# A change to a kernel

A Trainium2 kernel in raw Bass. Each change is traced through the code before it is run; then its result is given, and at the end why.

## The inputs

From the reference program:

~~~python
D_MODEL = 1024
BATCH = 1
SEQ = 512
DEPTH = 2
MEM_LEN = 256
ROPE_THETA = 10000.0
EPS = 1e-6
Q_BLOCK = 128
MAX_POS_OFFSET = 4096
DIFF_HEADS = 8
DIFF_HEAD_DIM = 64
DIFF_V_DIM = 2 * DIFF_HEAD_DIM
DIFF_QK_W = DIFF_HEADS * 2 * DIFF_HEAD_DIM
DIFF_V_W = DIFF_HEADS * DIFF_V_DIM
MLA_HEADS = 8
MLA_Q_LORA = 384
MLA_KV_LORA = 256
MLA_NOPE_DIM = 64
MLA_ROPE_DIM = 32
MLA_V_DIM = 64
MLA_QK_DIM = MLA_NOPE_DIM + MLA_ROPE_DIM
MLA_V_W = MLA_HEADS * MLA_V_DIM
CROSS_HEADS = 4
CROSS_HEAD_DIM = 128
CROSS_W = CROSS_HEADS * CROSS_HEAD_DIM
N_BRANCHES = 3
D_FF = 4 * D_MODEL
IN_SIZES = (DIFF_QK_W, DIFF_QK_W, DIFF_V_W, MLA_Q_LORA, MLA_KV_LORA + MLA_ROPE_DIM, CROSS_W, N_BRANCHES * D_MODEL)
IN_WIDTH = sum(IN_SIZES)
D_MIX = D_MODEL
W_GROUP = D_MIX // 4
HEAD_DIM = 64
ROT_DIM = HEAD_DIM // 4
ROPE_THETA_2 = 500000.0
DSA_HEADS = W_GROUP // HEAD_DIM
IDX_HEADS = 8
IDX_DIM = 32
IDX_ROT = IDX_DIM // 4
DSA_TOPK = 256
NSA_HEADS = W_GROUP // HEAD_DIM
CMP_LEN = 32
def setup_inputs(seed=0):
    out = dict(first_inputs(seed))
    for name, value in second_inputs(seed + 1).items():
        if name != "x":
            out[name + "_2"] = value
    return out
def setup_inputs(seed=0):
    import zlib
    import numpy as np
    out = dict(_drawn_inputs(seed))
    spreads = {}
    factors = {'g_mix': 4.753,
     'b_gate': 8.0,
     'diff_q_gain': 8.0,
     'diff_k_gain': 7.863,
     'diff_lambda': 3.702,
     'diff_out_gain': 7.744,
     'mla_qa_gain': 8.0,
     'mla_kva_gain': 8.0,
     'mla_q_gain': 8.0,
     'mla_k_gain': 8.0,
     'mem_gain': 8.0,
     'cross_q_gain': 8.0,
     'cross_k_gain': 8.0,
     'g_mlp': 2.876,
     'pe_cmp_2': 64.0,
     'norm_w_2': 4.89,
     'w_cmp_k_2': 8.0,
     'w_cmp_v_2': 3.893,
     'pool_scale_2': 8.0}
    for name, (base, spread) in spreads.items():
        noise = np.random.default_rng([zlib.crc32(name.encode()), seed]).standard_normal(out[name].shape)
        drawn = base * np.exp(spread * noise) if base else spread * noise
        out[name] = __import__('jax').numpy.asarray(drawn.astype(out[name].dtype))
    for name, factor in factors.items():
        out[name] = (out[name] * factor).astype(out[name].dtype)
    return out
~~~

## The kernel

This version passes the check below. Parts that the changes do not touch are left out, as marked.

~~~python
from contextlib import ExitStack
import math
import numpy as np
import concourse.bass as bass
from concourse import mybir
F32 = mybir.dt.float32
BF16 = mybir.dt.bfloat16
F32R = mybir.dt.float32r
I32 = mybir.dt.int32
ALU = mybir.AluOpType
ACT = mybir.ActivationFunctionType
AX = mybir.AxisListType
P = 128
SEQ, D, DEPTH, MEM = 512, 1024, 2, 256
TT = SEQ // P
KC = D // P
W512 = 512
EPS = 1e-6
NEG = -1e30
MARK = -3e38
DH, DHD = 8, 64
MH, MQK, MNOPE, MROPE, MV = 8, 96, 64, 32, 64
QLORA, KVLORA = 384, 256
CH, CHD = 4, 128
FF = 4 * D
C_DQ, C_DV, C_LAT, C_XQ, C_GATE = 0, 2048, 3072, 3744, 4256
LATW = QLORA + KVLORA + MROPE
HD2, IH, ID, TOPK = 64, 8, 32, 128
NCMP, CLEN, CSTR = 31, 32, 16
ROT, IROT = 16, 8
A_Q, A_K, A_V, A_QI, A_KI, A_WI = 0, 256, 320, 384, 640, 672
A_W = 680
Z_AGATE, Z_B, Z_BGATE, Z_C = 680, 936, 1588, 1844
B_Q, B_KC, B_VC, B_KS, B_VS, B_KW, B_VW, B_G = 0, 256, 320, 384, 448, 512, 576, 640
B_W = 652
SLOTS = 4
PARTS = 2
def slabs_of(groups):
    return [(name, k) for name, g in groups.items() if g.get("w") is not None for k in range(g["chunks"])]
class Order:
    def __init__(self, groups):
        self.groups = groups
        self.names = list(groups)
    def index(self, name):
        return self.names.index(name)
    def emptied(self, name):
        upto = self.names[:self.index(name) + 1]
        return (sum(self.groups[n]["by"] == "act" for n in upto),
                sum(self.groups[n]["by"] == "dve" for n in upto))
def program(nc, io, out):
    ctx = ExitStack()
    with ctx:
        def sb(name, shape, dt=F32):
            return ctx.enter_context(nc.sbuf_tensor(name, shape, dt))
        def sem(name):
            return ctx.enter_context(nc.semaphore(name))
        m = {}
        for name, floats in (("arena", 80 * 256), ("outs", 32 * 256)):
            m[name] = sb(name, [P, floats])
            m[name + "_at"] = nc.sbuf_base - 4 * floats
        m |= {
            "x": sb("x_res", [P, TT, D]),
            "ht": [sb(f"h_feature_major_{n}", [P, KC, SEQ], F32R) for n in ("high", "low")],
            "ring": sb("weight_ring", [P, SLOTS, W512]),
            "parts": sb("weight_parts", [P, PARTS, 2, W512], F32R),
            "zero": sb("zero", [P, 1]),
            "probs": sb("probs", [P, 2, 2, W512]),
            "probs_t": sb("probs_key_major", [P, 2, 2, W512]),
            "ident": sb("ident", [P, P]),
            "ident16": sb("ident16", [P, P], BF16),
            "causal16": sb("causal16", [P, P], BF16),
            "causal": sb("causal", [P, P]),
            "cmp16": sb("cmp_mask16", [P, TT, NCMP], BF16),
            "rope": sb("rope_tables", [P, TT, 96]),
            "small": sb("small", [P, 2304]),
            "negmax": sb("negmax", [P, 4, 2]),
            "rowsum": sb("rowsum", [P, 8, 2]),
            "recip": sb("recip", [P, 8, 2]),
        }
        assert m["arena_at"] % 32 == 0
        for name, where, at, chunks, width in (("memt", "arena_at", 0, KC, MEM), ("ot", "arena_at", 0, 16, SEQ),
                                               ("ut", "arena_at", 0, 16, SEQ), ("latt", "outs_at", 1024, 5, SEQ),
                                               ("mrg", "outs_at", 0, KC, SEQ)):
            m[name] = [nc.alloc_sbuf_tensor_at(f"{name}_{part}", [P, chunks, width], F32R,
                                               offset=m[where] + 4 * (at + k * chunks * width))
                       for k, part in enumerate(("high", "low"))]
        m["ps"] = ctx.enter_context(nc.psum_tensor("ps", [P, 8, W512], F32))
        loaded, tables, angles, sines, stored = (sem(n) for n in (
            "inputs_loaded", "tables_built", "angles_ready", "sines_ready", "output_stored"))
        prologue(nc, io, m, loaded, tables, angles, sines)
        one = {n: sem(n) for n in LAYER_SEMS}
        one["slab_landed"] = [sem(f"slab_landed{i}") for i in range(SLOTS)]
        layer_sems = range(one["slab_high"].num, one["slab_landed"][-1].num + 1)
        assert len(layer_sems) == len(LAYER_SEMS) + SLOTS
        with nc.Fori(0, DEPTH) as layer:
            block_one(nc, io, m, one, layer)
            nc.gpsimd.sem_clear(layer_sems)
            nc.all_engine_barrier()
        with nc.Fori(0, DEPTH) as layer:
            block_two(nc, io, m, one, layer)
            nc.gpsimd.sem_clear(layer_sems)
            nc.all_engine_barrier()
        epilogue(nc, io, m, out, loaded, tables, angles, sines, stored)
def prologue(nc, io, m, loaded, tables, angles, sines):
    small, rope = m["small"], m["rope"]
    pos_i = small[:, 0:TT].bitcast(I32)
    pos_f = small[:, TT:2 * TT]
    freq = small[:, 16:64]
    ang = small[:, 64:256].rearrange("p (t f) -> p t f", t=TT)
    turns = small[:, 256:448].rearrange("p (t f) -> p t f", t=TT)
    red = small[:, 448:832].rearrange("p (t f) -> p t f", t=TT)
    masks = small[:, 832:832 + P + TT * NCMP]
    C1 = 6.28125
    C2 = float(np.float32(2 * math.pi - C1))
    C3 = float(np.float32(2 * math.pi - C1 - C2))
    MAGIC = 1.5 * 2 ** 23
    PI = float(np.nextafter(np.float32(math.pi), np.float32(0)))
    with nc.Block() as block:
        @block.sync
        def _(sp):
            sp.dma_start(m["x"][:], io["x"].rearrange("a (t p) d -> p (a t) d", p=P)).then_inc(loaded, 16)
            sp.dma_start(m["ident"][:], io["c_ident"]).then_inc(loaded, 16)
            sp.dma_start(masks, io["c_masks"]).then_inc(loaded, 16)
            sp.dma_start(freq, io["c_freq"].partition_broadcast(P)).then_inc(loaded, 16)
            with nc.allow_non_contiguous_dma("positions, four bytes each"):
                sp.dma_start(pos_i, io["positions"].rearrange("a (t p) -> p (a t)", p=P)).then_inc(loaded, 16)
        @block.vector
        def _(dve):
            v = nc.vector
            dve.wait_ge(loaded, 5 * 16)
            v.memset(m["zero"][:], 0.0)
            v.tensor_copy(m["ident16"][:], m["ident"][:])
            v.tensor_copy(m["causal"][:], masks[:, 0:P])
            v.tensor_copy(m["causal16"][:], masks[:, 0:P])
            v.tensor_copy(m["cmp16"][:], masks[:, P:].rearrange("p (t n) -> p t n", t=TT))
            v.tensor_copy(pos_f, pos_i)
            v.drain()
            v.tensor_tensor(ang, pos_f.unsqueeze(2).broadcast_to([P, TT, 48]),
                            freq.unsqueeze(1).broadcast_to([P, TT, 48]), ALU.mult)
            v.drain()
            for k, shift in ((0, 0.25), (1, 0.0)):
                r = red[:, :, 48 * k:48 * (k + 1)]
                v.tensor_scalar(turns, ang, 1 / (2 * math.pi), shift, ALU.mult, ALU.add)
                v.drain()
                v.tensor_scalar(turns, turns, MAGIC, None, ALU.add)
                v.drain()
                v.tensor_scalar(turns, turns, MAGIC, None, ALU.subtract)
                v.drain()
                for i, c in enumerate((C1, C2, C3)):
                    v.scalar_tensor_tensor(r, turns, -c, ang if i == 0 else r, ALU.mult, ALU.add)
                    v.drain()
                if k == 0:
                    v.tensor_scalar(r, r, math.pi / 2, None, ALU.add)
                    v.drain()
                last = v.tensor_scalar(r, r, PI, -PI, ALU.min, ALU.max)
                v.drain()
            last = v.tensor_copy(small[:, 0:1], small[:, 1:2])
            last.then_inc(angles, 1)
        @block.scalar
        def _(act):
            act.wait_ge(angles, 1)
            nc.scalar.activation(rope[:], red, ACT.Sin).then_inc(sines, 1)
LAYER_SEMS = (
    "slab_high", "slab_split",
    "parts_free",
    "high_written",
    "banks_full",
    "act_emptied", "dve_emptied",
    "squares", "squares_used",
    "mean_squares", "roots",
    "small_loaded", "mem_loaded", "lam_dots", "lam_exps",
    "mem_normed", "h_normed", "cross_normed", "latent_normed", "diff_roped", "mla_roped",
    "outs_ready", "gated", "merging_done", "merged_high", "merged",
    "scores", "maxed", "exped", "turned", "turned_copied", "weighted", "finished",
    "index_scores", "index_relu", "index_added",
    "a_ready", "b_ready", "blocks_ready", "cmp_done", "cmp_ready", "chosen", "feature_done", "pooled",
    "w_small", "head_padded", "zeros", "h_normed_act", "row_scaled", "row_squares", "x_added",
)
class Layer:
    def __init__(self, nc, m, s, groups, layer):
        self.nc, self.m, self.s, self.groups, self.layer = nc, m, s, groups, layer
        self.order = Order(groups)
        self.slabs = slabs_of(groups)
        self.slab_at = {key: n for n, key in enumerate(self.slabs)}
        self.done = []
        self.highs = 0
    def banks(self, name):
        k = self.order.index(name) % 2
        return self.m["ps"][:, 4 * k:4 * k + 4, :]
    def load_slabs(self, sp):
        for n, (name, k) in enumerate(self.slabs):
            g = self.groups[name]
            if n >= SLOTS:
                sp.wait_ge(self.s["slab_split"], n - SLOTS + 1)
            c0, width = g["cols"]
            r0 = g.get("row0", 0) + k * P
            src = g["w"][bass.ds(self.layer, 1), r0:r0 + P, c0:c0 + width]
            sp.dma_start(self.m["ring"][:, n % SLOTS, 0:width],
                         src.rearrange("a p n -> (a p) n")).then_inc(self.s["slab_landed"][n % SLOTS], 16)
    def split_slabs(self, pool, between=None):
        for n, (name, k) in enumerate(self.slabs):
            if between and k == 0 and name in between:
                between[name]()
            width = self.groups[name]["cols"][1]
            raw = self.m["ring"][:, n % SLOTS, 0:width]
            high, low = (self.m["parts"][:, n % PARTS, j, 0:width] for j in range(2))
            pool.wait_ge(self.s["slab_landed"][n % SLOTS], 16 * (n // SLOTS + 1))
            if n >= PARTS:
                old, k_old = self.slabs[n - PARTS]
                if k_old == self.groups[old]["chunks"] - 1:
                    pool.wait_ge(self.s["banks_full"], self.order.index(old) + 1)
                else:
                    ended = sum(c < self.groups[x]["chunks"] - 1 for x, c in self.slabs[:n - PARTS + 1])
                    pool.wait_ge(self.s["parts_free"], ended)
            self.nc.gpsimd.tensor_tensor(high, raw, self.m["zero"][:].broadcast_to([P, width]),
                                         ALU.add).then_inc(self.s["slab_high"], 1)
            pool.wait_ge(self.s["slab_high"], n + 1)
            self.nc.gpsimd.tensor_tensor(low, raw, high.bitcast(F32), ALU.subtract).then_inc(self.s["slab_split"], 1)
    def emptied(self, eng, name):
        a, d = self.order.emptied(name)
        if a:
            eng.wait_ge(self.s["act_emptied"], a)
        if d:
            eng.wait_ge(self.s["dve_emptied"], d)
    def begin(self, pe, name):
        i = self.order.index(name)
        assert i == len(self.done), name
        self.done.append(name)
        if i >= 2:
            self.emptied(pe, self.order.names[i - 2])
    def project(self, pe, name, act, before=None):
        self.begin(pe, name)
        g, banks, parts = self.groups[name], self.banks(name), self.m["parts"]
        width, chunks, at = g["cols"][1], g["chunks"], g.get("at", 0)
        for k in range(chunks):
            n = self.slab_at[name, k]
            if before and k in before:
                before[k]()
            pe.wait_ge(self.s["slab_split"], n + 1)
            w = [parts[:, n % PARTS, j, 0:width] for j in range(2)]
            h = [part[:, at + k, :] for part in act]
            tiles = g.get("tiles", TT) if g["major"] == "token" else width // P
            for t in range(tiles):
                cut = slice(t * P, (t + 1) * P)
                for i, (a, b) in enumerate(((0, 0), (0, 1), (1, 0))):
                    if g["major"] == "token":
                        out, lhs, rhs = banks[:, t, 0:width], h[a][:, cut], w[b]
                    else:
                        out, lhs, rhs = banks[:, t, :], w[a][:, cut], h[b]
                    last = self.nc.tensor.matmul(out, lhs, rhs, start=k == 0 and i == 0, stop=k == chunks - 1 and i == 2)
            last.then_inc(self.s["banks_full" if k == chunks - 1 else "parts_free"], 1)
    def turn(self, pe, name, tiles, per_bank=W512):
        self.begin(pe, name)
        banks = self.banks(name)
        for bank, col, src in tiles:
            width = src.shape[1]
            dst = banks[0:width, bank, col:col + P]
            if width == P:
                last = self.nc.tensor.transpose(dst, src, self.m["ident"][:])
            else:
                last = self.nc.tensor.matmul(dst, src, self.m["ident"][:], start=True, stop=True)
        last.then_inc(self.s["banks_full"], 1)
    def turn_rows(self, pe, names, rows, normed):
        for name in names:
            self.begin(pe, name)
        for t, (signal, count) in enumerate(normed):
            pe.wait_ge(self.s[signal], count)
            for k, name in enumerate(names):
                for c in range(4):
                    src = rows[:, t, (4 * k + c) * P:(4 * k + c + 1) * P]
                    last = pe.transpose(self.banks(name)[:, c, t * P:(t + 1) * P], src, self.m["ident"][:])
                if t == TT - 1:
                    last.then_inc(self.s["banks_full"], 1)
    def row_scales(self, dve, stat):
        v = self.nc.vector
        v.drain()
        v.tensor_scalar(stat, stat, 1.0 / D, EPS, ALU.mult, ALU.add).then_inc(self.s["mean_squares"], 1)
    def norm_even(self, dve, stat, roots, rows, dst):
        v = self.nc.vector
        dve.wait_ge(self.s["roots"], roots)
        v.reciprocal(stat, stat).then_inc(self.s["row_scaled"], 1)
        v.drain()
        for t in range(0, TT, 2):
            v.tensor_scalar(dst[:, t, :], rows[:, t, :], stat[:, t:t + 1], None, ALU.mult).then_inc(self.s["h_normed"], 1)
    def norm_odd(self, act, stat, times, rows, dst):
        act.wait_ge(self.s["row_scaled"], times)
        for t in range(1, TT, 2):
            self.nc.scalar.activation(dst[:, t, :], rows[:, t, :], ACT.Copy, scale=stat[:, t:t + 1]).then_inc(self.s["h_normed_act"], 1)
    def squares_odd(self, act, stat, rows, junk):
        for t in range(1, TT, 2):
            last = self.nc.scalar.activation(junk[:, t, :], rows[:, t, :], ACT.Square, accum_out=stat[:, t:t + 1])
        last.then_inc(self.s["row_squares"], 1)
    def full(self, eng, name):
        eng.wait_ge(self.s["banks_full"], self.order.index(name) + 1)
    def write_high(self, name, pieces):
        self.full(self.nc.scalar, name)
        for high, low, src, gain in pieces:
            last = self.nc.scalar.activation(high, src, ACT.Copy, scale=gain)
        last.then_inc(self.s["high_written"], 1)
    def write_low(self, name, pieces):
        self.highs += 1
        self.nc.vector.wait_ge(self.s["high_written"], self.highs)
        for high, low, src, gain in pieces:
            last = self.nc.vector.scalar_tensor_tensor(low, src, gain, high.bitcast(F32), ALU.mult, ALU.subtract)
        last.then_inc(self.s["dve_emptied"], 1)
class Attention:
    def __init__(self, nc, m, s, units):
        self.nc, self.m, self.s, self.units = nc, m, s, units
    def steps(self, lo, hi, *parts, between=None):
        for i in range(lo, hi + max(lag for lag, _ in parts)):
            for lag, step in parts:
                if lo <= i - lag < hi:
                    step(i - lag)
            if between and i in between:
                between[i]()
    def scores(self, u):
        pe, a = self.nc.tensor, self.units[u]
        if u >= 2:
            pe.wait_ge(self.s["exped"], u - 1)
        if "after" in a:
            pe.wait_ge(self.s[a["after"][0]], a["after"][1])
        for j in range(2):
            bank = self.m["ps"][:, 2 * (u % 2) + j, :]
            last = pe.matmul(bank[:, 0:a["n"]], a["q"][j], a["k"][j], start=True, stop=a["mask"] is None)
            if a["mask"] is not None:
                rhs, col = a["mask"]
                last = pe.matmul(bank[:, col:col + rhs.shape[1]], self.m["ident16"][:], rhs, start=False, stop=True)
        last.then_inc(self.s["scores"], 1)
    def turn(self, u):
        pe, a = self.nc.tensor, self.units[u]
        pe.wait_ge(self.s["exped"], u + 1)
        if u >= 1:
            pe.wait_ge(self.s["turned_copied"], u)
        for j in range(2):
            for kb in range(0, a["n"], P):
                src = self.m["probs"][:, u % 2, j, kb:min(kb + P, a["n"])]
                width = src.shape[1]
                dst = self.m["ps"][0:width, 4 + j, kb:kb + P]
                if width == P:
                    last = pe.transpose(dst, src, self.m["ident"][:])
                else:
                    last = pe.matmul(dst, src, self.m["ident"][:], start=True, stop=True)
        last.then_inc(self.s["turned"], 1)
    def weight(self, u):
        pe, a = self.nc.tensor, self.units[u]
        pe.wait_ge(self.s["turned_copied"], u + 1)
        if u >= 2:
            pe.wait_ge(self.s["finished"], u - 1)
        blocks, rows = max(1, a["n"] // P), min(P, a["n"])
        for j in range(2):
            for kb in range(blocks):
                last = pe.matmul(self.m["ps"][:, 6 + u % 2, j * P:(j + 1) * P],
                                 self.m["probs_t"][0:rows, u % 2, j, kb * P:(kb + 1) * P], a["v"][j](kb),
                                 start=kb == 0, stop=kb == blocks - 1)
        last.then_inc(self.s["weighted"], 1)
    def maximum(self, u):
        dve, a = self.nc.vector, self.units[u]
        dve.wait_ge(self.s["scores"], u + 1)
        out = self.m["negmax"][:, u % 4, :]
        last = dve.tensor_reduce(out, self.m["ps"][:, 2 * (u % 2):2 * (u % 2) + 2, 0:a["n"]],
                                 AX.X, ALU.max, negate=True)
        if a.get("may_be_empty"):
            dve.drain()
            last = dve.tensor_scalar(out, out, 1e20, None, ALU.min)
        last.then_inc(self.s["maxed"], 1)
    def exp(self, u):
        act, a = self.nc.scalar, self.units[u]
        act.wait_ge(self.s["maxed"], u + 1)
        if u >= 2:
            act.wait_ge(self.s["turned"], u - 1)
        for j in range(2):
            last = act.activation(self.m["probs"][:, u % 2, j, 0:a["n"]],
                                  self.m["ps"][:, 2 * (u % 2) + j, 0:a["n"]], ACT.Exp,
                                  bias=self.m["negmax"][:, u % 4, j:j + 1],
                                  accum_out=self.m["rowsum"][:, u % 8, j:j + 1])
        last.then_inc(self.s["exped"], 1)
    def copy(self, u):
        act, a = self.nc.scalar, self.units[u]
        act.wait_ge(self.s["turned"], u + 1)
        if u >= 2:
            act.wait_ge(self.s["weighted"], u - 1)
        rows, width = min(P, a["n"]), max(P, a["n"])
        act.activation(self.m["probs_t"][0:rows, u % 2, :, 0:width], self.m["ps"][0:rows, 4:6, 0:width],
                       ACT.Copy).then_inc(self.s["turned_copied"], 1)
def view(buf, at, *shape):
    size = int(np.prod(shape))
    names = "abcd"[:len(shape)]
    flat = buf[:, at:at + size]
    if len(shape) == 1:
        return flat
    return flat.rearrange(f"p ({' '.join(names)}) -> p {' '.join(names)}",
                          **{n: x for n, x in zip(names[1:], shape[1:])})
class Columns:
    def __init__(self, buf):
        self.buf, self.at = buf, 0
    def take(self, *shape):
        got = view(self.buf, self.at, *shape)
        self.at += int(np.prod(shape))
        assert self.at <= self.buf.shape[1], self.at
        return got
def bc(ap, shape, *axes):
    for a in axes:
        ap = ap.unsqueeze(a)
    return ap.broadcast_to(list(shape))
def block_one(nc, io, m, s, layer):
    tok = lambda w, c0, width, chunks=KC, by="act", **kw: dict(w=w, cols=(c0, width), chunks=chunks, major="token", by=by, **kw)
    feat = lambda w, c0, chunks=KC, by="act", **kw: dict(w=w, cols=(c0, W512), chunks=chunks, major="feature", by=by, **kw)
    turned, parts = dict(by="act"), dict(by="dve")
    w_in = io["w_in"]
    groups = {
        "h_t0": parts, "h_t1": parts, "mem_t0": parts, "mem_t1": parts,
        "xq": tok(w_in, C_XQ, W512),
        "mk": tok(io["w_mem_kv"], 0, W512, tiles=2), "mv": tok(io["w_mem_kv"], W512, W512, tiles=2),
        "dq0": tok(w_in, 0, W512), "dq1": tok(w_in, W512, W512),
        "dk0": tok(w_in, 2 * W512, W512), "dk1": tok(w_in, 3 * W512, W512),
        "xq_t": turned, "mk_t": turned,
        "lat0": tok(w_in, C_LAT, W512), "lat1": tok(w_in, C_LAT + W512, 256),
        "dv0": tok(w_in, C_DV, W512), "lat_t0": parts, "lat_t1": parts,
        "d_t0": turned, "d_t1": turned, "dv1": tok(w_in, C_DV + W512, W512), "d_t2": turned, "d_t3": turned,
        "qb0": tok(io["w_mla_qb"], 0, W512, QLORA // P), "qb1": tok(io["w_mla_qb"], W512, MH * MQK - W512, QLORA // P),
        "kvb0": tok(io["w_mla_kvb"], 0, W512, KVLORA // P, at=3), "kvb1": tok(io["w_mla_kvb"], W512, W512, KVLORA // P, at=3),
        "m_t0": turned, "m_t1": turned, "m_t2": turned, "m_t3": turned,
    }
    merge_order = ["gate00", "o_t0", "o_t1", "gate01", "y00", "o_t2", "o_t3", "gate02", "y01", "y02"]
    merge_order += [f"{kind}1{b}" for b in range(3) for kind in ("gate", "y")]
    y_of = ((io["w_diff_o"], KC, 0), (io["w_mla_o"], 4, 8), (io["w_cross_o"], 4, 12))
    for name in merge_order:
        half, b = int(name[-2]) if name[0] != "o" else 0, int(name[-1])
        if name[0] == "g":
            groups[name] = feat(w_in, C_GATE + b * D + half * W512)
        elif name[0] == "y":
            groups[name] = feat(y_of[b][0], half * W512, y_of[b][1], by="dve", at=y_of[b][2])
        else:
            groups[name] = parts
    for half in range(2):
        groups[f"wo{half}"] = tok(io["w_out"], half * W512, W512, by="dve")
    groups["h2_t0"] = parts
    groups["h2_t1"] = parts
    ups = FF // W512 // 2
    for f in range(2):
        for j in range(ups):
            groups[f"up{f}{j}"] = feat(io["w_mlp1"], (f * ups + j) * W512, by="dve")
        for half in range(2):
            groups[f"down{f}{half}"] = tok(io["w_mlp2"], half * W512, W512, FF // P // 2, by="dve", row0=f * FF // 2)
    L = Layer(nc, m, s, groups, layer)
    full = L.full
    x, ht, arena, outs, ps, ident = m["x"], m["ht"], m["arena"], m["outs"], m["ps"], m["ident"]
    qk = view(arena, 0, TT, 2048)
    qkt = view(arena, 8192, 16, SEQ)
# ... lines 450 to 509 left out
    A = Attention(nc, m, s, units)
# ... lines 511 to 532 left out
    def four(name, dst, at, gains, width=SEQ):
        return [(dst[0][:, at + c, :], dst[1][:, at + c, :], L.banks(name)[:, c, 0:width], gains(at + c)) for c in range(4)]
# ... lines 535 to 539 left out
    split["lat_t1"] = [(latt[0][:, 4, :], latt[1][:, 4, :], L.banks("lat_t1")[:, 0, :], latg[:, 4:5])]
    split |= {f"o_t{k}": four(f"o_t{k}", ot, 4 * k, (lambda k: outg) if k < 2 else (lambda k: 1.0)) for k in range(4)}
    with nc.Block() as block:
        @block.sync
        def _(sp):
            sp.dma_start(memx, io["mem"].rearrange("a (t p) d -> p (a t) d", p=P)).then_inc(s["mem_loaded"], 16)
            L.load_slabs(sp)
        @block.gpsimd
        def _(pool):
            def pad_heads():
                L.emptied(pool, "kvb1")
                halves = (slice(0, 64), slice(64, 128))
                for j, r in enumerate(halves):
                    nc.gpsimd.memset(padded[r, :, 1 - j, :], 0.0).then_inc(s["zeros"], 1)
                    pool.wait_ge(s["zeros"], j + 1)
                for h in range(DH):
                    if h >= 2:
                        pool.wait_ge(s["scores"], U1 + TT * (h - 1))
                    for j, r in enumerate(halves):
                        nc.gpsimd.tensor_copy(padded[r, h % 2, j, :], qkt[r, h, :]).then_inc(s["head_padded"], 1)
                        pool.wait_ge(s["head_padded"], 2 * h + j + 1)
            L.split_slabs(pool, {"gate00": pad_heads})
        @block.tensor
        def _(pe):
            def halves(first, second):
                return {0: lambda: L.emptied(pe, first), 4: lambda: L.emptied(pe, second)}
# ... lines 566 to 605 left out
            for name in merge_order:
                if name[0] == "g":
                    L.project(pe, name, ht)
                elif name[0] == "y":
                    L.project(pe, name, ot, {0: lambda b=int(name[-1]): L.emptied(pe, ("o_t1", "o_t2", "o_t3")[b])})
                else:
                    k = int(name[-1])
                    if k == 0:
# ... lines 614 to 619 left out
            for f in range(2):
                for j in range(ups):
                    L.project(pe, f"up{f}{j}", ht, halves("h2_t0", "h2_t1") if f == j == 0 else None)
                for half in range(2):
                    L.project(pe, f"down{f}{half}", ut,
                              {4 * j: lambda j=j: L.emptied(pe, f"up{f}{j}") for j in range(ups)} if half == 0 else None)
        @block.scalar
        def _(act):
# ... lines 628 to 633 left out
            def roots(buf):
                root[0] += 1
                act.wait_ge(s["mean_squares"], root[0])
                a.activation(buf, buf, ACT.Sqrt).then_inc(s["roots"], 1)
            squares = [0]
            def square(name, tiles=TT):
                if squares[0]:
                    act.wait_ge(s["squares_used"], squares[0])
                squares[0] += 1
                a.activation(sq[:, 0:tiles * W512].rearrange("p (t n) -> p t n", t=tiles), L.banks(name)[:, 0:tiles, :],
                             ACT.Square).then_inc(s["squares"], 1)
            def empty(name, dst, tiles=4, width=W512):
                full(act, name)
                a.activation(dst, L.banks(name)[:, 0:tiles, 0:width], ACT.Copy).then_inc(emptied, 1)
            def scaled(name, pieces):
                full(act, name)
                for dst, bank, rows, width, gain in pieces:
                    last = a.activation(dst, L.banks(name)[0:rows, bank, 0:width], ACT.Copy, scale=gain)
                last.then_inc(emptied, 1)
# ... lines 653 to 665 left out
            roots(st_cross)
            for g, name in enumerate(("dq0", "dq1", "dk0", "dk1")):
                full(act, name)
                square(name)
# ... lines 670 to 743 left out
        def _(dve):
            v = nc.vector
            norm, used = [0], [0]
            def rstd(buf, sizes):
                v.drain()
                for part, size in sizes:
                    last = v.tensor_scalar(part, part, 1.0 / size, EPS, ALU.mult, ALU.add)
                last.then_inc(s["mean_squares"], 1)
                norm[0] += 1
                dve.wait_ge(s["roots"], norm[0])
                v.reciprocal(buf, buf)
                v.drain()
            def sum_squares(dst, src, junk):
                v.scalar_tensor_tensor(junk, src, 1.0, src, ALU.mult, ALU.mult, accum_out=dst)
            def head_sums(dst, tiles, heads, width):
                used[0] += 1
                dve.wait_ge(s["squares"], used[0])
                v.tensor_reduce(dst, sq[:, 0:tiles * heads * width].rearrange("p (t h d) -> p t h d", t=tiles, h=heads),
                                AX.X, ALU.add).then_inc(s["squares_used"], 1)
            for t in range(0, TT, 2):
# ... lines 764 to 783 left out
            v.drain()
            for kind, (g, tab) in enumerate(((0, cos), (1, sin), (1, cos), (0, sin))):
                for t in range(TT):
                    v.tensor_tensor(tabs[:, kind, t, :, :], qkg[:, :, 32 * g:32 * (g + 1)],
# ... lines 788 to 893 left out
            def square_mla(t, which):
                src, st = both[which]
                v.tensor_tensor(squared, src[:, t], src[:, t], ALU.mult)
                v.drain()
                v.tensor_reduce(st[:, t, :], squared, AX.X, ALU.add)
                v.drain()
            def mean_mla():
                v.tensor_scalar(st_both, st_both, 1.0 / MQK, EPS, ALU.mult, ALU.add).then_inc(s["mean_squares"], 1)
                norm[0] += 1
            def rstd_mla():
                dve.wait_ge(s["roots"], norm[0])
                v.reciprocal(st_both, st_both)
                v.drain()
                v.tensor_scalar(st_qm, st_qm, MQK ** -0.5, None, ALU.mult)
                v.drain()
            def scale_mla(t, which):
                src, st = both[which]
                last = v.tensor_tensor(src[:, t], src[:, t], bc(st[:, t, :], [P, MH, MQK], 2), ALU.mult)
                if t == TT - 1 and which:
                    last.then_inc(s["mla_roped"], 1)
# ... lines 914 to 918 left out
            L.emptied(dve, "kvb1")
            A.steps(U1, U2, (0, A.maximum), (3, finish), between={prep_first + k: f for k, f in enumerate(pieces)})
            A.steps(U2, U3, (0, A.maximum), (3, finish))
            v.drain()
# ... lines 923 to 932 left out
            for name in merge_order:
                if name[0] == "o":
                    L.write_low(name, split[name])
                elif name[0] == "y":
# ... lines 937 to 941 left out
                    g = gates[(3 * half + b) % 2]
                    v.tensor_tensor(merging if b == 0 else gated, L.banks(name), g, ALU.mult).then_inc(s["dve_emptied"], 1)
                    if b:
                        v.drain()
# ... lines 946 to 953 left out
            def add_to_x(name, half):
                full(dve, name)
                cols = x[:, :, half * W512:(half + 1) * W512]
                v.tensor_tensor(cols, L.banks(name), cols, ALU.add).then_inc(s["dve_emptied"], 1)
# ... lines 958 to 983 left out
def block_two(nc, io, m, s, layer):
# ... lines 985 to 999 left out
    L = Layer(nc, m, s, groups, layer)
# ... lines 1001 to 1028 left out
    units = []
    rows = (slice(0, 64), slice(64, 128))
    for p2 in range(2):
        for i in range(TT):
# ... lines 1033 to 1040 left out
    for p2 in range(2):
        for i in range(TT):
            n = (i + 1) * P
            units.append(dict(kind="dsa", pair=p2, i=i, n=n, mask=(chosen[:, i, 0:n] if i else m["causal16"][:], 0),
                              q=[b[:, p2, i * P:(i + 1) * P] for b in qa_pad], k=[kat[:, 0:n]] * 2,
                              v=[lambda kb: za[:, kb, A_V:A_V + P]] * 2, at=0))
    A = Attention(nc, m, s, units)
    U = len(units)
# ... lines 1049 to 1058 left out
    small += [(pool_w[r, k, g * HD2:(g + 1) * HD2], one("pool_w_2")[:, 2 * k + g].rearrange("a c d -> (a c) d"))
              for g, r in enumerate(rows) for k in range(2)]
    n_small = 16 * len(small)
    split = [[(ht[0][:, 4 * k + j, :], ht[1][:, 4 * k + j, :], L.banks(f"h_t{k}")[:, j, :], norm_w[:, 4 * k + j:4 * k + j + 1])
              for j in range(4)] for k in range(2)]
    with nc.Block() as block:
        @block.sync
        def _(sp):
            L.load_slabs(sp)
        @block.gpsimd
        def _(pool):
            nc.gpsimd.memset(pool_w, 0.0).then_inc(s["w_small"], 1)
            L.split_slabs(pool)
        @block.tensor
        def _(pe):
# ... lines 1074 to 1078 left out
            def index_scores(i, quad):
                name = f"ix{i}{quad}"
                L.begin(pe, name)
                for r in range(4):
                    last = t_.matmul(L.banks(name)[:, r, 0:(i + 1) * P], qit[32 * r:32 * r + 32, quad, i * P:(i + 1) * P],
                                     kit[32 * r:32 * r + 32, 0:(i + 1) * P], start=True, stop=True)
                last.then_inc(s["banks_full"], 1)
            pe.wait_ge(s["a_ready"], 1)
            L.turn(pe, "a_t0", [(b, t * P, src) for t in range(TT) for b, src in enumerate(
                (za[:, t, 0:P], za[:, t, P:2 * P], dup[:, 0, t, :], dup[:, 1, t, :]))])
            L.turn(pe, "a_t1", [(b, t * P, za[:, t, A_QI + b * P:A_QI + (b + 1) * P]) for t in range(TT) for b in range(2)])
# ... lines 1090 to 1093 left out
            pe.wait_ge(s["b_ready"], 1)
            L.turn(pe, "b_t0", [(b, t * P, src) for t in range(TT) for b, src in enumerate(
                (zb[:, t, 0:P], zb[:, t, P:2 * P], dup[:, 2, t, :], dup[:, 3, t, :]))])
            L.turn(pe, "b_t1", [(0, t * P, zb[:, t, B_KC:B_KC + P]) for t in range(TT)])
# ... lines 1098 to 1103 left out
            for j in range(CLEN):
                for b, r in enumerate(rows):
                    last = t_.matmul(L.banks("cmp")[0:NCMP, b, 0:HD2], blocks[r, j, :], wcmp[r, j, :],
                                     start=j == 0, stop=j == CLEN - 1)
# ... lines 1108 to 1125 left out
            pe.wait_ge(s["finished"], U)
            L.turn(pe, "mix_t", [(b, t * P, src[:, t, (b % 2) * P:(b % 2 + 1) * P]) for t in range(TT) for b, src in enumerate((oa, oa, ob, ob))])
            L.emptied(pe, "mix_t")
            L.project(pe, "wo0", mixed)
# ... lines 1130 to 1139 left out
            def empty(name, pieces):
                full(act, name)
                for dst, src, func, scale in pieces:
                    last = a.activation(dst, src, func, scale=scale)
                last.then_inc(done, 1)
            def relu_of(w):
                i, quad = index[w]
                name = f"ix{i}{quad}"
                full(act, name)
                if w >= 2:
                    act.wait_ge(s["index_added"], w - 1)
                a.activation(relu[:, w % 2, :, 0:(i + 1) * P], L.banks(name)[:, :, 0:(i + 1) * P], ACT.Relu,
                             scale=ID ** -0.5).then_inc(done, 1)
# ... lines 1153 to 1183 left out
        def _(dve):
            v = nc.vector
            def rotate(x1, x2, cos, sin, shape):
                a_, b_ = (view(tmp, 1024 * k, *shape)[0:x1.shape[0]] for k in range(2))
                v.tensor_tensor(a_, x2, sin, ALU.mult)
                v.tensor_tensor(b_, x1, sin, ALU.mult)
                v.drain()
                v.tensor_tensor(x1, x1, cos, ALU.mult)
                v.tensor_tensor(x2, x2, cos, ALU.mult)
                v.drain()
                v.tensor_tensor(x1, x1, a_, ALU.subtract)
                v.tensor_tensor(x2, x2, b_, ALU.add)
                v.drain()
            def rotate_heads(buf, at, heads, width, half, table):
                hv = buf[:, :, at:at + heads * width].rearrange("p t (h d) -> p t h d", h=heads)
                shape = (TT, heads, half)
                cs = [bc(rope2[:, :, table + k * half:table + (k + 1) * half], (P,) + shape, 2) for k in range(2)]
                rotate(hv[:, :, :, 0:half], hv[:, :, :, half:2 * half], cs[0], cs[1], shape)
# ... lines 1202 to 1227 left out
            def choose(i):
                n = (i + 1) * P
                for quad in range(2):
                    w = 2 * (i - 1) + quad
                    L.emptied(dve, f"ix{i}{quad}")
                    for r in range(4):
# ... lines 1234 to 1236 left out
                        if h == 0:
                            last = v.tensor_scalar(score[:, 0:n], src, wi, None, ALU.mult)
                        else:
                            last = v.scalar_tensor_tensor(score[:, 0:n], src, wi, score[:, 0:n], ALU.mult, ALU.add)
                        if r < 3:
# ... lines 1242 to 1290 left out
            def mix_in(src, at):
                v.tensor_copy(mixed[0][:, at:at + 4, :], src)
                v.drain()
                return v.tensor_tensor(mixed[1][:, at:at + 4, :], src, mixed[0][:, at:at + 4, :].bitcast(F32), ALU.subtract)
# ... lines 1295 to 1315 left out
            def finish(n):
# ... lines 1317 to 1324 left out
                sums = ps[:, 6 + n % 2, 0:2 * P].rearrange("p (j d) -> p j d", j=2)[:, :, unit["at"]:unit["at"] + HD2]
                cols = slice(p2 * P, (p2 + 1) * P)
                if unit["kind"] == "dsa":
                    v.tensor_tensor(oa[:, i, cols].rearrange("p (j d) -> p j d", j=2), sums, bc(r, [P, 2, HD2], 2),
# ... lines 1329 to 1333 left out
                dst = ob[:, i, cols].rearrange("p (j d) -> p j d", j=2)
                last = v.tensor_tensor(dst if unit["kind"] == 0 else part, sums, bc(r, [P, 2, HD2], 2), ALU.mult)
                if unit["kind"]:
                    v.drain()
# ... lines 1338 to 1355 left out
        def _(sp):
            sp.dma_start(gain, io["final_norm_w_2"].partition_broadcast(P)).then_inc(loaded, 16)
            for t in range(TT):
                sp.wait_ge(tables, t + 1)
                sp.dma_start(out[0, t * P:(t + 1) * P, :], y[:, t, :]).then_inc(stored, 16)
            sp.wait_ge(stored, 16 * TT)
        @block.scalar
        def _(act):
            act.wait_ge(angles, 2)
            nc.scalar.activation(st, st, ACT.Sqrt).then_inc(sines, 1)
        @block.vector
        def _(dve):
            v = nc.vector
            for t in range(TT):
                v.scalar_tensor_tensor(y[:, t, :], x[:, t, :], 1.0, x[:, t, :], ALU.mult, ALU.mult, accum_out=st[:, t:t + 1])
            v.drain()
            v.tensor_scalar(st, st, 1.0 / D, EPS, ALU.mult, ALU.add).then_inc(angles, 1)
            dve.wait_ge(sines, 2)
            v.reciprocal(st, st)
            v.drain()
            dve.wait_ge(loaded, 6 * 16)
            for t in range(TT):
                v.scalar_tensor_tensor(y[:, t, :], x[:, t, :], st[:, t:t + 1], gain, ALU.mult, ALU.mult).then_inc(tables, 1)
# ... lines 1379 to 1388 left out
    def rope2(pos, half):
        inv = (500000.0 ** (-np.arange(half, dtype=f) / f(half)).astype(np.float64)).astype(f)
        ang = pos.astype(f)[:, None] * inv[None, :]
        return np.concatenate([np.cos(ang), np.sin(ang)], axis=1).astype(f)
# ... lines 1393 to 1402 left out
_INS = ["x", "mem", "positions", "g_mix", "w_in", "b_gate", "diff_q_gain", "diff_k_gain", "diff_lambda",
# ... lines 1404 to 1407 left out
def kernel(**inputs):
# ... lines 1409 to 1413 left out
    for name, a in {**given, **constants()}.items():
        arrays[f"in_{name}"] = a
        io[name] = nc.dram_tensor(f"in_{name}", a.shape, mybir.dt.from_np(a.dtype), kind="ExternalInput").ap()
    out = nc.dram_tensor("out", (1, SEQ, D), F32, kind="ExternalOutput").ap()
# ... lines 1418 to 1421 left out
~~~

## The check

Each version is built for the chip and then run in the instruction-level simulator with its race detector on. The run must end, and the outputs must be finite and agree with the reference within bounds. A version can fail by a data race, a semaphore race, a deadlock, NaN or inf, wrong values, a read of memory that it has not written, or a refusal by the build. The simulator fills memory that was never written with NaN and refuses most reads of bytes that still belong to an earlier tile. The race detector takes semaphore waits and drains, with what follows from them, as order. Queue order serves between TensorE's matmuls and transposes, except in the row-tile case below; on another engine it does not order a compute instruction's write after an earlier compute instruction's read, whatever the distance. It also counts as data races, when nothing orders them, two engines on one PSUM bank and 32-partition quadrant, reads included; two matmuls from different row tiles of one tiling mode into one bank and quadrant; and two Pool instructions in which different Q7 cores both read or both write the same 16 partitions, the cores being counted from each operand's start partition. A wait on an engine's compute instruction covers its earlier compute instructions. Most reads of SBUF or PSUM bytes last written under another tensor's name are refused, padding included.

## Change 1, to the kernel above

~~~diff
--- before.py
+++ after.py
@@ -236,17 +236,18 @@
             n = self.slab_at[name, k]
             if before and k in before:
                 before[k]()
-            pe.wait_ge(self.s["slab_split"], n + 1)
             w = [parts[:, n % PARTS, j, 0:width] for j in range(2)]
             h = [part[:, at + k, :] for part in act]
             tiles = g.get("tiles", TT) if g["major"] == "token" else width // P
-            for t in range(tiles):
-                cut = slice(t * P, (t + 1) * P)
-                for i, (a, b) in enumerate(((0, 0), (0, 1), (1, 0))):
+            for i, (a, b) in enumerate(((0, 0), (1, 0), (0, 1))):
+                if i != 1:
+                    pe.wait_ge(self.s["slab_split" if b else "slab_high"], n + 1)
+                for t in range(tiles):
+                    cut = slice(t * P, (t + 1) * P)
                     if g["major"] == "token":
                         out, lhs, rhs = banks[:, t, 0:width], h[a][:, cut], w[b]
                     else:
-                        out, lhs, rhs = banks[:, t, :], w[a][:, cut], h[b]
+                        out, lhs, rhs = banks[:, t, :], w[b][:, cut], h[a]
                     last = self.nc.tensor.matmul(out, lhs, rhs, start=k == 0 and i == 0, stop=k == chunks - 1 and i == 2)
             last.then_inc(self.s["banks_full" if k == chunks - 1 else "parts_free"], 1)
     def turn(self, pe, name, tiles, per_bank=W512):
~~~

### Trace

1. The diff has one hunk, in `project`.
 - The wait `slab_split >= n + 1` before the slab's matmuls is removed.
 - The three-term loop becomes the outer one and the tile loop the inner one. The terms become (0,0), (1,0), (0,1), with `a` indexing the activation and `b` the weight.
 - New waits are `slab_high >= n + 1` at i=0 and `slab_split >= n + 1` at i=2.
 - The feature-major operands change from `w[a]`, `h[b]` to `w[b]`, `h[a]`.
 - Buffers touched: `parts[:, n % 2, 0/1]`, activation halves, and the group's PSUM banks 0-3 or 4-7. No new names appear.

2. Are the same products summed? Old token terms were h0·w0, h0·w1, h1·w0. New ones are h0·w0, h1·w0, h0·w1. Old feature terms were w0·h0, w0·h1, w1·h0; new ones are w0·h0, w0·h1, w1·h0. The sets agree in both layouts, and only fp32 addition order moves. Shapes hold: a lhs cut is 128 columns, and rhs is `width` or 512 columns, at most one bank.

3. Is an accumulation broken by interleaving tiles? At k=0, i=0 the loop writes t=0..3 with `start` true, each to `banks[:, t, ...]`, a bank of its own. The Trainium skill's PSUM page says a first matmul clears the bits of its own 2 KiB bank only. The start for t=1 therefore leaves t=0's bits alone. At i=1 and i=2 `start` is false and each bank adds. At k=3 all twelve matmuls add. At the last k, `stop` is set at i=2 for every t. For `mk`, with tiles=2, only banks 0 and 1 are used; for `lat1`, width 256 of four banks. One start per bank per group remains.

4. Is high(n) complete when i=0 and i=1 read it? Pool issues `tensor_tensor(high, raw, ...)` with `then_inc(slab_high, 1)`, and this is the printed increment of that semaphore. Slab 0: PE waits 1, met by high(0). Slab 1: it waits 2, and high(1) sits behind `pool.wait_ge(slab_high, 1)` in the queue. For slab 40 the value 41 needs the forty-first high. Since Pool waits on each high before continuing, no two high increments are ever outstanding together, so a value n+1 can only mean high(n). At i=1, `b` is 0, so the skipped wait covers nothing new.

5. Is low(n) complete at i=2? There `b` is 1, and `"slab_split" if b else "slab_high"` selects `slab_split >= n + 1`, incremented by the low instruction. Only the last pass reads `w[1]`. That closes the read.

6. Can Pool touch bytes PE now reads early? During i=0 and i=1 Pool may write low(n), which is `parts[:, slot, 1]`, while PE reads `parts[:, slot, 0]`. Pool also reads high there, but a read by PE and a read by Pool in SBUF do not conflict. Pool may write high(n+1) in the other slot. High(n+2) reuses this slot and waits for `parts_free` or `banks_full`, which come from `last`.

7. Does `last` still cover every read? `last` is now i=2, t=tiles-1, the final matmul issued. Matmuls complete in program order by the skill's TensorE page, so its increment follows all reads of both parts and all bank writes. For n=2 with an 8-chunk group, `ended` is 1 and slab 0's single `parts_free` meets it. The counts stay one per slab.

8. Did the removed wait carry other order, for instance for activations or `pad_heads`? Between high(n) and low(n) Pool waits only on its own `slab_high`. Every foreign wait (`slab_landed`, `parts_free`, `banks_full`, and those inside `between[name]()`) precedes high(n). So `slab_high >= n+1` inherits the same foreign history. The `before[k]()` callbacks and `begin`'s `emptied` still run ahead of i=0, and they guard both activation halves and the banks. In `gate00` both waits come after `pad_heads`.

9. Could it deadlock? PE at i=0 needs high(n); PE at i=2 needs low(n), which needs only high(n). Neither needs any result of slab n on PE. `load_slabs` still waits `slab_split >= n-3`, produced by Pool without PE's slab n. No cycle forms.

10. Is clearing ordered? `slab_high` is the first number of `layer_sems`. The last PE wait on it precedes that project's final `slab_split` wait and matmuls, inside the Block; the clear comes after the Block, as for `slab_split`, on which PE already waited. Nothing new escapes it.

11. Row tiles: operands span 128 partitions throughout, so no different row tile is introduced.

12. Weighing: no fault was found. The riskiest new access is the i=0 read of `w[0]` before low(n) exists, closed by `then_inc(self.s["slab_high"], 1)` together with PE's `pe.wait_ge(self.s["slab_split" if b else "slab_high"], n + 1)`. The forecast is that the version will pass.

Verdict before the run: it passes the check (chance of passing: 96 in 100).

### Result

The version passed the check.

## Why change 1 passed

A near version failed with a data race:

~~~text
RaceCondition: Single-core race (core 0)
READ(weight_parts) without proper synchronization with prior op WRITE(weight_parts) which is Pool instruction #221, but this READ is only synchronized with Pool instructions through #220.
Prior Instruction I-2391 :  PL TensorTensor wait:S[slab_high]>=99 out=[dt.float32r@weight_parts_set+512:[[2048, 128], [1, 512]]] in=[dt.float32@weight_ring_set+1024:[[2048, 128], [1, 512]], dt.float32@weight_parts_set:[[2048, 128], [1, 512]]] op=AluOpType.subtract  update:S[slab_split]++1
[cut]
~~~

From that version to this one:

~~~diff
--- before.py
+++ after.py
@@ -248,5 +248,5 @@
                         out, lhs, rhs = banks[:, t, 0:width], h[a][:, cut], w[b]
                     else:
-                        out, lhs, rhs = banks[:, t, :], w[a][:, cut], h[b]
+                        out, lhs, rhs = banks[:, t, :], w[b][:, cut], h[a]
                     last = self.nc.tensor.matmul(out, lhs, rhs, start=k == 0 and i == 0, stop=k == chunks - 1 and i == 2)
             last.then_inc(self.s["banks_full" if k == chunks - 1 else "parts_free"], 1)
~~~

The easiest place to break was the feature-major branch. Pass i=1 now runs after only `slab_high >= n + 1`, so it may read `w[0]` but not `w[1]`, which Pool's subtract may still be writing. The terms are `((0, 0), (1, 0), (0, 1))`. The token line already used `h[a]` and `w[b]`, and the line `w[b][:, cut], h[a]` makes the feature line agree. Both layouts then touch the low weights only at i=2, behind `slab_split`.

The near version kept `w[a][:, cut], h[b]`, so (1,0) read `w[1]` at i=1. Its message fits. The prior write is the subtract after `slab_high >= 99`, so n=98, and it writes `weight_parts` +512, which is slot 0, j=1. Counting slabs, `xq` through `kvb1` fill 0 to 97, so slab 98 is chunk 0 of `gate00`, the first feature group. The read is ordered only through Pool #220, likely the high write of that slab, and the subtract is #221. The reader is cut from the message; likely it is the i=1 matmul.

The rule comes from the message and the check: a read of what another engine wrote needs a wait that covers the write, and `slab_high` does not cover the later subtract.

Slot reuse stays safe because `last` is the final matmul, and the Trainium skill's TensorE page has matmuls complete in program order.

The trace in hindsight. The forecast was right. Step 5 decided it: only the pass with `b` equal to 1 reads `w[1]`, and that pass waits on `slab_split`. Step 2 recorded the operand swap but treated it as a matter of the sum. The near version forms the same three products and still races, so the swap matters for order; step 5 relies on it without saying so. The pass settles, for this checker, the doubts over the early high read, interleaved accumulation, slot reuse, deadlock and the clear. The chip was not run.

To carry over. When one wait is split so that each half of a buffer is awaited separately, check in every layout branch which loop index selects the half, and that each pass reads only a half that its own wait or an earlier one on that engine covers.
